# A change to a kernel

A Trainium2 kernel in raw Bass. Each change is traced through the code before it is run; then its result is given, and at the end why.

## The inputs

From the reference program:

~~~python
D_MODEL = 1024
BATCH = 1
SEQ = 128
DEPTH = 2
DEC_BATCH = 1
DEC_SEQ = 512
PAST_LEN = 256
GRID_W = 64
HEAD_DIM = 64
MIX_WIDTH = D_MODEL
GROUP_WIDTH = MIX_WIDTH // 4
GROUP_HEADS = GROUP_WIDTH // HEAD_DIM
GLA_HEADS = GROUP_HEADS
GLA_LOWRANK = 16
GLA_TAU = 16.0
GLA_CHUNK = 64
SWA_HEADS = GROUP_HEADS
SWA_KV_HEADS = 2
SWA_WINDOW = 128
SWA_BLOCK = 128
NA_HEADS = GROUP_HEADS
NA_KH = 8
NA_KW = 16
GDN_HEADS = GROUP_HEADS
GDN_CONV = 3
GDN_CHUNK = 64
D_FF = 2816
N_EXPERTS = 8
TOP_K = 2
D_FF_EXPERT = 1024
N_DENSE = (DEPTH + 1) // 2
N_MOE = DEPTH // 2
ROPE_BASE = 10000.0
CTX_BLOCK = 128
EPS = 1e-6
NEG_INF = -1e30
SWA_KV_WIDTH = SWA_KV_HEADS * HEAD_DIM
IN_SPLITS = [GROUP_WIDTH] * 4 + [GLA_LOWRANK] * 2 + [GROUP_WIDTH, SWA_KV_WIDTH, SWA_KV_WIDTH] + [GROUP_WIDTH] * 3 + [GROUP_WIDTH] * 4 + [GDN_HEADS] * 4
IN_COLS = sum(IN_SPLITS)
kernel_name = 'hybrid_parallel_heads_diffusion_step'
~~~

The reference program's inputs, by name, type and shape:

~~~text
x_prompt: float32 [1, 128, 1024]
x_sample: float32 [1, 512, 1024]
cache_swa_k: float32 [1, 2, 2, 256, 64]
cache_swa_v: float32 [1, 2, 2, 256, 64]
cache_na_k: float32 [1, 2, 4, 256, 64]
cache_na_v: float32 [1, 2, 4, 256, 64]
state_gla: float32 [1, 2, 2, 4, 64, 64]
state_gdn: float32 [1, 2, 2, 4, 64, 64]
c: float32 [1, 1024]
c_ctx: float32 [1024]
w_mod: float32 [2, 1024, 6144]
b_mod: float32 [2, 6144]
norm1_g: float32 [2, 1024]
norm2_g: float32 [2, 1024]
w_in: float32 [2, 1024, 3376]
w_out: float32 [2, 1024, 1024]
gla_wup: float32 [2, 2, 16, 256]
gla_bup: float32 [2, 2, 256]
gla_onorm: float32 [2, 64]
swa_qnorm: float32 [2, 64]
swa_knorm: float32 [2, 64]
swa_sink: float32 [2, 4]
na_qnorm: float32 [2, 64]
na_knorm: float32 [2, 64]
na_rpb: float32 [2, 4, 15, 31]
gdn_conv: float32 [2, 3, 768]
gdn_alog: float32 [2, 2, 4]
gdn_dtbias: float32 [2, 2, 4]
gdn_onorm: float32 [2, 64]
ffn_w1: float32 [1, 1024, 2816]
ffn_w3: float32 [1, 1024, 2816]
ffn_w2: float32 [1, 2816, 1024]
moe_router: float32 [1, 1024, 8]
moe_w1: float32 [1, 8, 1024, 1024]
moe_w3: float32 [1, 8, 1024, 1024]
moe_w2: float32 [1, 8, 1024, 1024]
~~~

## The kernel

This version passes the check below. Parts that the changes do not touch are left out, as marked.

~~~python
from contextlib import ExitStack
import numpy as np
import concourse.bass as bass
from concourse import mybir
F32 = mybir.dt.float32
BF16 = mybir.dt.bfloat16
F16 = mybir.dt.float16
ALU = mybir.AluOpType
ACT = mybir.ActivationFunctionType
AX = mybir.AxisListType
P = 128
D = 1024
KT = D // P
NP_TOK, NS_TOK = 128, 512
T = NP_TOK + NS_TOK
STREAMS = ((0, NP_TOK), (NP_TOK, T))
PIECES = ((0, 512), (512, T))
DEPTH = 2
L = 64
# ... lines 20 to 22 left out
FF = 2816
NE = 8
WCOL = 256
SLOT = KT * WCOL
NSLOT = 4
W_SCALE = 512.0
N_MOD, N_IN, N_OUT = 6 * D // WCOL, 12, D // WCOL
DENSE_ITEMS = FF // WCOL
EXPERT_ITEMS = 4
CAP = 128
# ... lines 33 to 37 left out
AQ, AK, AV, SMALL, AR, SQ, SK, NQ, NK, DQ, DK, DV, DR = 0, 2, 4, 6, 7, 9, 11, 12, 14, 16, 18, 20, 22
NBLK = 24
R_BETA, R_DEC = 32, (64, 96)
C_N1, C_N2, C_BMOD, C_BUP, C_AON, C_SQN, C_SKN, C_SINK, C_NQN, C_NKN, C_CONV, C_ALOG, C_DTB, C_DON, C_EPS, C_ONE, \
    C_ZERO = 0, 8, 16, 64, 68, 69, 70, 71, 75, 76, 77, 95, 96, 97, 98, 99, 100
NPAR = 101
OA, OB, OC, OD = 0, 2, 4, 6
def build(nc, A):
    with ExitStack() as ctx:
        def sb(name, shape, dt=F32):
            return ctx.enter_context(nc.sbuf_tensor(name, shape, dt))
        def sem(name):
            return ctx.enter_context(nc.semaphore(name))
        xT = sb("xT", [P, KT, T])
        hT = sb("hT", [P, KT, T])
        pj = sb("pj", [P, NBLK, T])
        vtok = sb("vtok", [P, 5, V_COLS])
        scan = sb("scan", [P, 8, T])
        ring = sb("ring", [P, NSLOT, SLOT])
        work = sb("work", [P, 20, 256])
        ident = sb("ident", [P, P])
        ones = sb("ones", [P, P])
        blk = sb("blk", [P, P])
        sel = sb("sel", [P, 4, P])
# ... lines 62 to 68 stand in the diff
        cv = sb("cv", [P, 2, V_COLS])
        st_a = [sb(f"st_a{s}", [P, 2, 2, L]) for s in range(2)]
        st_d = [sb(f"st_d{s}", [P, 2, 2, L]) for s in range(2)]
        par = sb("par", [P, DEPTH, NPAR])
        wup = sb("wup", [32, DEPTH, 4, P])
        cT = sb("cT", [P, KT, 2])
        mod = sb("mod", [P, 48, 2])
        s1 = sb("s1", [P, 2, KT, 2])
# ... lines 77 to 80 left out
        before = sb("before", [P, P], BF16)
        tokid = sb("tokid", [P, 5], F16)
        block_expert = sb("block_expert", [P, BLOCKS], mybir.dt.int32)
        ps = ctx.enter_context(nc.psum_tensor("ps", [P, 8 * 512], F32))
# ... lines 85 to 92 left out
        def pair(n):
            return ps[:, (n % 4) * 1024:(n % 4) * 1024 + T]
        def bank(n, w=512):
            return ps[:, n * 512:n * 512 + w]
# ... lines 97 to 101 left out
        def split_h(phase):
            region = pj[:, 16:24, :].rearrange("p a b -> p (a b)") if phase == "ffn" else scr
            return [x.rearrange("p (k t) -> p k t", k=KT) for x in halves(region, KT * T)]
# ... lines 105 to 117 left out
        w_used = sem("w_used")
        w_loaded += [sem(f"w_loaded{i}") for i in range(NSLOT, NRING)]
        x_loaded = [sem(f"x_loaded{i}") for i in range(2)]
# ... lines 121 to 131 stand in the diff
            gla_masked gla_copied gla_pm gla_state""".split()
        S = {n: sem(n) for n in names}
        block = ctx.enter_context(nc.Block())
        met = {"pe": 0, "dve": 0, "act": 0}
        def meet(who, eng):
            met[who] += 1
            eng.drain().then_inc(meeting, 1)
            eng.wait_ge(meeting, 3 * met[who])
        base_mod = [0, 0]
        base_in, base_out, base_ffn = [0, 0], [0, 0], [0, 0]
# ... lines 142 to 188 left out
        def split_hi(act, phase, n, shift=0, hshift=0):
            act.wait_ge(w_loaded[n % NSLOT], shift * 16 + 16 * uses(n))
            nc.scalar.mul(split_slot(phase, n)[0], ring[:, n % NSLOT, :], W_SCALE).then_inc(S["w_high"], 1)
            n_hi["act"] += 1
        def split_lo(dve, phase, n, shift=0, hshift=0):
            n_hi["dve"] += 1
            dve.wait_ge(S["w_high"], hshift + n_hi["dve"])
            nc.vector.scalar_tensor_tensor(split_slot(phase, n)[1], ring[:, n % NSLOT, :], W_SCALE,
                                           split_slot(phase, n)[0], ALU.mult, ALU.subtract).then_inc(w_used, 1)
        def split_act(act, phase):
            hi, lo = split_h(phase)
            for a in range(0, KT, 4):
                nc.scalar.copy(hi[:, a:a + 4, :], hT[:, a:a + 4, :]).then_inc(S["h_high"], 1)
        def split_dve(dve, phase):
            hi, lo = split_h(phase)
            for a in range(0, KT, 4):
                n_h["dve"] += 1
                dve.wait_ge(S["h_high"], n_h["dve"])
                nc.vector.tensor_tensor(lo[:, a:a + 4, :], hT[:, a:a + 4, :], hi[:, a:a + 4, :], ALU.subtract)
            dve.drain().then_inc(S["h_low"], 1)
        def split_pe(pe):
            n_h["pe"] += 1
            pe.wait_ge(S["h_low"], n_h["pe"])
        n_h = {"dve": 0, "pe": 0}
        def sigmoid(act, l, out, x, scale=1.0):
# ... lines 214 to 241 left out
        def mod_dve(dve, l):
# ... lines 243 to 258 left out
            for w, c in ((0, C_N1), (1, C_N2)):
                nc.vector.scalar_tensor_tensor(s1[:, w], mod[:, 24 * w + 8:24 * w + 16, :], 1.0,
                                               par[:, l, c:c + 8].unsqueeze(2).to_broadcast([P, 8, 2]),
                                               ALU.add, ALU.mult)
            meet("dve", dve)
        def mod_act(act, l):
# ... lines 265 to 312 stand in the diff
        HALF = N_PROD // 2
        vt = vtok[:, :, :].rearrange("p a b -> p (a b)")
        tail = wk[:, 2 * SLOT:2 * SLOT + T]
        gla_dl = wk[:, 2 * SLOT + T:2 * SLOT + T + 40].rearrange("p (e a) -> p e a", e=4)
# ... lines 317 to 327 left out
        def product_pe(pe, l, j):
            hp = split_h("mix")
            if j >= 2:
                pe.wait_ge(S["prod_free_a" if j % 2 else "prod_free_v"], l * HALF + j // 2)
            if j < NBLK:
                n, m = base_in[l] + j // 2, slice(j % 2 * P, j % 2 * P + P)
                pe.wait_ge(w_used, n + 1)
# ... lines 335 to 340 stand in the diff
                h, t = divmod(j - NBLK, 5)
                n, at, c1 = base_in[l] + N_IN + h, slice(t * P, t * P + P), (WCOL, V_COLS - WCOL)[h]
                pe.wait_ge(w_used, n + 1)
                w = w3k(split_slot("mix", n))
# ... lines 345 to 347 left out
            mm.then_inc(S["prod_ready"], 1)
# ... lines 349 to 353 left out
        def decay_pe(pe, l, d):
            if d == 0:
                pe.wait_ge(S["prod_free_v"], l * HALF + 1)
            else:
                pe.wait_ge(S["decay_read"], 2 * l + 1)
# ... lines 359 to 363 left out
        def decay_dve(dve, l, d):
# ... lines 365 to 369 left out
            dve.drain().then_inc(S["decay_read"], 1)
            z = zrows[:, 2 * d:2 * d + 2]
            nc.vector.scalar_tensor_tensor(z, decay[d], 2.0, z, ALU.mult, ALU.subtract).then_inc(S["decay_in"], 1)
        def decay_act(act, l):
# ... lines 374 to 376 left out
            nc.scalar.activation(gla_buf, gla_buf, ACT.Ln, bias=par[:, l, C_ONE:C_ONE + 1],
                                 scale=1.0).then_inc(S["decay_ln"], 1)
# ... lines 379 to 388 left out
        def decay_last_act(act, l):
            act.wait_ge(S["decay_scanned"], l + 1)
            for d in range(2):
                nc.scalar.activation(gla_dl[:, 2 * d:2 * d + 2], decay[d][:, :, (L - 1 if d == 0 else 0)::L], ACT.Exp,
                                     bias=par[:, l, C_ZERO:C_ZERO + 1], scale=1.0 / 16)
        rates = pj[:, SMALL, :]
# ... lines 395 to 576 left out
        def n_ln_act(act, l, i):
            act.wait_ge(S["front_sum"], 6 * l + 5 + i)
            for b in range(2):
                ins = nc.scalar.activation((vrow + [tail])[2 * i + b], pair(2 + b), ACT.Ln, bias=par[:, l, C_EPS:C_EPS + 1],
                                           scale=1.0 / L)
# ... lines 582 to 613 left out
        def conv_exp_act(act, l, q):
            act.wait_ge(S["conv_ready"], 3 * l + q + 1)
            if q == 2:
                act.wait_ge(S["conv_sq"], 2 * l + 1)
            sigmoid(act, l, CONV_E[q], pj[:, 2 * q:2 * q + 2, :]).then_inc(S["conv_exp"], 1)
        def conv_silu_dve(dve, l, q):
# ... lines 620 to 623 left out
            if q < 2:
                nc.vector.tensor_tensor(y, x, x, ALU.mult).then_inc(S["conv_sq"], 1)
        def conv_sum_pe(pe, l, q):
            pe.wait_ge(S["conv_sq"], 2 * l + q + 1)
            if q == 0:
                pe.wait_ge(S["front_ln"], 6 * l + 6)
            else:
                pe.wait_ge(S["conv_r"], 2 * l + 1)
# ... lines 632 to 634 left out
            mm.then_inc(S["conv_sum"], 1)
        def conv_norm_act(act, l, q):
            act.wait_ge(S["conv_sum"], 2 * l + q + 1)
# ... lines 638 to 641 left out
            nc.scalar.activation(r, r, ACT.Exp, bias=par[:, l, C_ZERO:C_ZERO + 1], scale=-0.5).then_inc(S["conv_r"], 1)
        def conv_norm_dve(dve, l, q):
            dve.wait_ge(S["conv_r"], 2 * l + q + 1)
# ... lines 645 to 675 stand in the diff
                if j in (1, 2):
                    decay_pe(pe, l, j - 1)
# ... lines 678 to 684 left out
                    rope_pe(pe, l, j - 16)
                if 19 <= j <= 20:
# ... lines 687 to 694 stand in the diff
                if p % 2 == 0:
                    act.wait_ge(S["prod_ready"], l * N_PROD + p)
                    dst, src = product_out(p - 1)
                    nc.scalar.mul(dst, src, 1.0 / W_SCALE).then_inc(S["prod_free_a"], 1)
# ... lines 699 to 714 left out
                if p in (23, 25):
# ... lines 716 to 724 stand in the diff
            nc.vector.memset(st_d[0][:], 0.0)
            nc.vector.memset(hT[:, OA:OA + 2, :], 0.0)
            for p in range(1, N_PROD + 1):
                if p % 2 == 1:
                    dve.wait_ge(S["prod_ready"], l * N_PROD + p)
                    dst, src = product_out(p - 1)
                    nc.vector.tensor_scalar(dst, src, 1.0 / W_SCALE, None, ALU.mult).then_inc(S["prod_free_v"], 1)
# ... lines 732 to 746 left out
                if p == 4:
# ... lines 748 to 753 stand in the diff
                    s_apply_dve(dve, l)
# ... lines 755 to 764 left out
                if p in (24, 27):
# ... lines 766 to 774 stand in the diff
            for i, ob in enumerate((OA, OD)):
                x = hT[:, ob:ob + 2, :]
                sq = nc.vector.tensor_tensor(wk[:, 2 * i * T:(2 * i + 2) * T].rearrange("p (b t) -> p b t", b=2), x, x, ALU.mult)
            sq.then_inc(S["hn_sq"], 1)
            dve.wait_ge(S["hn_r"], l + 1)
# ... lines 780 to 794 left out
        def scan_out_pe(pe, l):
            meet("pe", pe)
            pe.wait_ge(S["hn_sq"], l + 1)
# ... lines 798 to 800 left out
            mm.then_inc(S["hn_sum"], 1)
            meet("pe", pe)
        def scan_out_act(act, l):
# ... lines 804 to 806 left out
            act.wait_ge(S["hn_sum"], l + 1)
# ... lines 808 to 811 left out
            nc.scalar.activation(r, r, ACT.Exp, bias=par[:, l, C_ZERO:C_ZERO + 1], scale=-0.5).then_inc(S["hn_r"], 1)
# ... lines 813 to 832 left out
        DVE_AT, ACT_AT = interleave(DVE_EARLY, DVE_LATE), interleave(ACT_EARLY, ACT_LATE)
# ... lines 834 to 842 stand in the diff
        def gbuf(w, n, size=512):
# ... lines 844 to 873 left out
            return x.rearrange("p (n two s) -> p n two s", two=2, s=2 ** v)[:, :, which, :]
# ... lines 875 to 880 stand in the diff
                    out = ps[64 * p:64 * p + 64, 7 * 512 + 128 + 8 * a:7 * 512 + 136 + 8 * a]
                    decays = ident[64:P, 64:P].rearrange("p (d x) -> p d x", d=2)[:, :, p:p + 3:2]
                    nc.tensor.matmul(out[:, 0:4].rearrange("p (d g) -> p d g", d=2), rates[64:P, at], decays,
                                     start=True, stop=True)
                    mm = nc.tensor.matmul(out[:, 4:8], rates[:, at], ident[:, R_BETA + p:R_BETA + p + 7:2],
                                          start=True, stop=True)
            mm.then_inc(S["gdn_cols"], 1)
# ... lines 888 to 908 stand in the diff
            nc.vector.tensor_tensor(c_egb, c_egc, c_beta, ALU.mult)
        def gdn_pe(pe, l, w, x):
            K, Q, V = ((lambda h, g, at, r=r: pj[h, r + g, at]) for r in (DK, DQ, DV))
            if x == "P":
                if w >= 2:
                    gdn_wait(pe, "gdn_el", l, w - 2, "s1")
# ... lines 915 to 971 left out
        def gdn_act(act, l, w, i, late):
            zero = par[:, l, C_ZERO:C_ZERO + 1]
            x = (LATE if late else EARLY)[i]
            if x == "P":
# ... lines 976 to 985 left out
                nc.scalar.activation(gbuf(w, G_E), gbuf(w, G_E), ACT.Exp, bias=zero, scale=-1.0).then_inc(S["gdn_cp"], 1)
            elif x[0] == "U" and x != "U0":
                gdn_wait(act, "gdn_mm", l, w, x)
                nc.scalar.copy(gbuf(w, G_US), gbank(w, 0)).then_inc(S["gdn_cp"], 1)
            elif x == "W":
                gdn_wait(act, "gdn_mm", l, w, "W")
                nc.scalar.copy(gbuf(w, G_W, 1024), ps[:, (4 * (w % 2) + 2) * 512:(4 * (w % 2) + 4) * 512]).then_inc(S["gdn_cp"], 1)
            elif x == "NQ":
                gdn_wait(act, "gdn_mm", l, w, "NQ")
                nc.scalar.mul(gbuf(w, G_N), gbank(w, 0), -1.0).then_inc(S["gdn_cp"], 1)
        def level(w, v):
# ... lines 997 to 1003 stand in the diff
            ident8 = eye.unsqueeze(1).to_broadcast([P, 8, L])
            def g8(n):
                return gbuf(w, n).rearrange("p (u c) -> p u c", u=8)
            if x == "P":
# ... lines 1008 to 1017 left out
                tt(g8(G_XT), ident8, g8(G_LV0), ALU.subtract).then_inc(S["gdn_el"], 1)
            elif x == "U0":
                gdn_wait(dve, "gdn_mm", l, w, "U0")
                tt(g8(G_X), ident8, gbank(w, 0).rearrange("p (u c) -> p u c", u=8), ALU.subtract).then_inc(S["gdn_el"], 1)
            elif x[0] == "U":
# ... lines 1023 to 1025 left out
                if v < 5:
                    ins = level(w, v + 1)
                if v == 1:
# ... lines 1029 to 1032 left out
                    tt(gbuf(w, G_QK), gbuf(w, G_QK), gbuf(w, G_E), ALU.mult).then_inc(S["gdn_el"], 1)
                elif v == 2:
                    kb = gbuf(w, G_KB, 1024).rearrange("p (d g n k c) -> p d k g n c", d=2, g=2, n=2, k=2)
                    for d in range(2):
                        tt(kb[:, d, 0], gdir4(gbank(w, 3), d), gcols(c_beta, w, d), ALU.mult)
                        ins = tt(kb[:, d, 1], gdir4(gbank(w, 2), d), gcols(c_egb, w, d), ALU.mult)
                    ins.then_inc(S["gdn_el"], 1)
                elif v == 3:
                    for d in range(2):
                        ins = tt(gdir4(gbuf(w, G_KE), d), gdir4(gbank(w, 2), d), gcols(c_kec, w, d), ALU.mult)
# ... lines 1043 to 1045 left out
                else:
                    for d in range(2):
                        ins = tt(gdir(gbuf(w, G_QD), d), gdir(gbuf(w, G_QD), d), pj[:, DQ:DQ + 2, gtok(w, d)], ALU.mult)
                    ins.then_inc(S["gdn_el"], 1)
            elif x[0] == "X":
                v = int(x[1])
                gdn_wait(dve, "gdn_mm", l, w, x)
                for d in range(2):
# ... lines 1054 to 1058 left out
                    ins = tt(y, y, blocks_of(gbank(w, 1)[:, 256 + 128 * d:384 + 128 * d], v), ALU.subtract)
# ... lines 1060 to 1063 left out
            elif x[0] == "C":
# ... lines 1065 to 1068 left out
                for d in range(2):
# ... lines 1070 to 1075 left out
                    ins = tt(o, o, gbank(w, 3)[:, 2 * L * d:2 * L * d + 2 * L].rearrange("p (g c) -> p g c", g=2), ALU.add)
# ... lines 1077 to 1159 left out
        def attn_dve(dve, l):
# ... lines 1161 to 1167 left out
            def logits(u):
# ... lines 1169 to 1179 left out
                else:
                    t = x["t"] - 1
                    bias = rpb[:, x["h"], 7 - 2 * t:15 - 2 * t, :].rearrange("p m c -> p (m c)")
# ... lines 1183 to 1210 left out
        def attn_act(act, l):
# ... lines 1212 to 1217 left out
            for u in range(NU + 1):
# ... lines 1219 to 1224 left out
                if u > 0:
# ... lines 1226 to 1230 left out
                    nc.scalar.copy(ptbuf(v)[:, 0:n], ps[:, 4 * 512:4 * 512 + n]).then_inc(S["pt_copied"], 1)
# ... lines 1232 to 1235 left out
        def out_pe(pe, l):
            hp = split_h("mix")
            for d in range(KT):
                n = base_out[l] + d // 2
                pe.wait_ge(w_used, n + 1)
                if d >= 4:
                    pe.wait_ge(S["out_free"], l * KT + d - 3)
                w = w3k(split_slot("mix", n))
                m = slice(d % 2 * P, d % 2 * P + P)
                for a, b in PIECES:
                    for k in range(KT):
# ... lines 1247 to 1259 stand in the diff
                                                     xT[:, d, a:b], ALU.mult, ALU.add)
            return ins
        def out_dve(dve, l):
            split_lo(dve, "mix", base_out[l])
            split_lo(dve, "mix", base_out[l] + 1)
            for d in range(KT):
                dve.wait_ge(S["out_ready"], l * KT + d + 1)
# ... lines 1267 to 1273 stand in the diff
        lg3 = wk[:, 0:5 * NE].rearrange("p (t e) -> p t e", t=5)
        ge3 = wk[:, 64:64 + 5 * NE].rearrange("p (t e) -> p t e", t=5)
# ... lines 1276 to 1310 left out
            j = 2 * t + c
            return (ring[:, j // 2, :] if j < 8 else hf[:, 0:SLOT])[:, D * (j % 2):D * (j % 2) + D]
# ... lines 1313 to 1318 stand in the diff
            for g in range(10):
                if g == 7:
# ... lines 1321 to 1333 left out
        def router_act(act):
            def copy(g):
                act.wait_ge(S["ht_ready"], g + 1)
                nc.scalar.copy(htok[:, g // 2, 512 * (g % 2):512 * (g % 2) + 512], bank(1 + g % 7)).then_inc(S["hrow_copied"], 1)
# ... lines 1338 to 1340 left out
            nc.scalar.activation(wk[:, 64:64 + 5 * NE], wk[:, 0:5 * NE], ACT.Exp,
                                 bias=par[:, 1, C_ZERO:C_ZERO + 1]).then_inc(S["rt_exp"], 1)
            for g in range(3, 10):
                copy(g)
        def router_dve(dve):
            tt, ts = nc.vector.tensor_tensor, nc.vector.tensor_scalar
# ... lines 1347 to 1370 left out
            blocks, base, end, t0 = (small[:, 32 + NE * j:40 + NE * j] for j in range(4))
# ... lines 1372 to 1581 left out
        def moe_act(act):
# ... lines 1583 to 1605 left out
            for t in range(5):
                act.wait_ge(y_back[t], 32)
                nc.scalar.activation(ybuf(t, 0), ybuf(t, 0), ACT.Identity, bias=par[:, 1, C_ZERO:C_ZERO + 1],
                                     scale=gates[:, t:t + 1]).then_inc(S["y_scaled"], 1)
# ... lines 1610 to 1613 left out
        def hid_dve(dve, q):
            dve.wait_ge(S["hd_high"], q + 1)
            hi, lo = (x.rearrange("p c s -> p (c s)") for x in hid_buf(q))
            nc.vector.tensor_tensor(lo, bank(6 + q % 2)[:, 0:256], hi, ALU.subtract).then_inc(S["hd_low"], 1)
        def moe_dve(dve):
# ... lines 1619 to 1639 left out
            for t in range(5):
# ... lines 1641 to 1646 left out
                nc.vector.tensor_tensor(y, y, xtok[:, t, :], ALU.add).then_inc(S["y_summed"], 1)
        def act_buf(i):
# ... lines 1649 to 1663 stand in the diff
        def down_pe(pe, n, item, q0):
            pe.wait_ge(w_used, n + 1)
            pe.wait_ge(S["hid_ready"], 2 * item + 2)
            w = w3k(split_slot("ffn", n), 2)
            hid = act_buf(item)
            for d in range(KT):
                q = q0 + d
                pe.wait_ge(S["f_free"], q - 3)
# ... lines 1672 to 1676 left out
        def up_act(act, item, q0):
            for c in range(2):
# ... lines 1679 to 1682 left out
                sigmoid(act, 0, pj[:, 12 + c, :], pair(q), 1.0 / W_SCALE).then_inc(S["f_exp"], 1)
        def up_dve(dve, item, q0):
            hi, lo = act_buf(item)
            for c in range(2):
# ... lines 1687 to 1689 left out
                nc.vector.scalar_tensor_tensor(e, pair(q), 1.0 / W_SCALE, e, ALU.mult,
                                               ALU.mult).then_inc(S["f_free"], 1)
                dve.drain()
                dve.wait_ge(S["f_ready"], q + 2)
                nc.vector.scalar_tensor_tensor(e, pair(q + 1), 1.0 / W_SCALE, e, ALU.mult,
                                               ALU.mult).then_inc(S["f_free"], 1)
                dve.drain()
# ... lines 1697 to 1706 stand in the diff
                split(n, None)
            up(0, 0, 0)
            split(4, 4)
            for i in range(DENSE_ITEMS):
# ... lines 1711 to 1722 left out
                    down(i, q, 2 + 3 * i)
# ... lines 1724 to 1741 stand in the diff
            return [("ffn", base_ffn[l] + n) for n in range(2)] if l == 0 else []
        def moe_sp(sp):
# ... lines 1744 to 1747 left out
            sp.wait_ge(w_used, base_ffn[1])
# ... lines 1749 to 1808 left out
        def _(pool):
            for l in range(DEPTH):
# ... lines 1811 to 1814 left out
                pool.wait_ge(S["proj_done"], l + 1)
# ... lines 1816 to 1828 left out
        def _(pe):
            pe.wait_ge(c_loaded, 32)
            meet("pe", pe)
# ... lines 1832 to 1838 stand in the diff
                attn_pe(pe, l)
                split_pe(pe)
                out_pe(pe, l)
                norm_pe(pe, 2 * l + 1)
                if l == 1:
# ... lines 1844 to 1850 stand in the diff
            act.wait_ge(c_loaded, 32)
            nc.scalar.preload_act_table_set("natural_log_exp_and_others")
            nc.scalar.activation(cE[:], cT[:], ACT.Exp, bias=par[:, 0, C_ZERO:C_ZERO + 1], scale=-1.0)
            meet("act", act)
            for l in range(DEPTH):
# ... lines 1856 to 1875 stand in the diff
            dve.wait_ge(c_loaded, 32)
            meet("dve", dve)
            nc.vector.tensor_scalar(cE[:], cE[:], 1.0, None, ALU.add)
# ... lines 1879 to 1883 left out
            for l in range(DEPTH):
# ... lines 1885 to 1892 stand in the diff
                in_dve(dve, l)
# ... lines 1894 to 1897 left out
                attn_dve(dve, l)
# ... lines 1899 to 1910 stand in the diff
    def bits(m):
        return (m * 0x3F80).astype(np.uint16)
# ... lines 1913 to 1915 left out
    sel = np.zeros((P, 4, P))
# ... lines 1917 to 1934 left out
    c["incl"] = np.broadcast_to(inc[:, :, None, :], (P, 2, 2, L))
    lv = []
    for s in (1, 2, 4, 8, 16, 32):
# ... lines 1938 to 1944 stand in the diff
    cs = np.clip(col - 8, 0, L - 16)
    m = ((col[None, :] >= cs[:, None]) & (col[None, :] < cs[:, None] + 16))[f]
    c["nmask"] = np.stack([m * 1.0, np.where(m, 0.0, NEG)], 1)
# ... lines 1948 to 1987 left out
    par = np.zeros((P, DEPTH, NPAR), f32)
# ... lines 1989 to 2046 left out
    return tuple(np.ascontiguousarray(a) for a in out)
~~~

## The check

Each version is built for the chip and then run in the instruction-level simulator with its race detector on. The run must end, and the outputs must be finite and agree with the reference within bounds. A version can fail by a data race, a semaphore race, a deadlock, NaN or inf, wrong values, a read of memory that it has not written, or a refusal by the build. The simulator fills memory that was never written with NaN and refuses most reads of bytes that still belong to an earlier tile. The race detector takes semaphore waits and drains, with what follows from them, as order. Queue order serves between TensorE's matmuls and transposes, except in the row-tile case below; on another engine it does not order a compute instruction's write after an earlier compute instruction's read, whatever the distance. It also counts as data races, when nothing orders them, two engines on one PSUM bank and 32-partition quadrant, reads included; two matmuls from different row tiles of one tiling mode into one bank and quadrant; and two Pool instructions in which different Q7 cores both read or both write the same 16 partitions, the cores being counted from each operand's start partition. A wait on an engine's compute instruction covers its earlier compute instructions. Most reads of SBUF or PSUM bytes last written under another tensor's name are refused, padding included.

## Change 1, to the kernel above

~~~diff
--- before.py
+++ after.py
@@ -62,7 +62,8 @@
         rot = sb("rot", [P, P])
         cmask = sb("cmask", [P, 2, T], BF16)
         incl = sb("incl", [P, 2, 2, L], BF16)
-        lvl = sb("lvl", [P, 6, 2, 2, L], BF16)
+        lvl = sb("lvl", [P, 6, 2, L], BF16)
+        gcol_sb = sb("gcol_sb", [P, 384])
         swamask = sb("swamask", [P, 3 * P])
         nmask = sb("nmask", [P, 2, L])
         ck = sb("ck", [P, 3, PAST])
@@ -121,11 +122,12 @@
         y_back = [sem(f"y_back{i}") for i in range(5)]
         meeting = sem("meeting")
         names = """front_sq front_sum front_r decay_ready decay_read decay_in decay_ln blocks_ready ht_ready
+            sq_ready sq_free xs_ready hi_ready hk_ready
             m_high m_used m_done s_ready e_ready t_ready hd_high hd_low xt_ready xg_high xg_low
             y_free y_stored oh_ready tab_mm tab_ready xk_mm xk_free diag_ready rt_logits rt_shift rt_exp rt_chosen
             rt_rank slots_ready hrow_copied hrow_stored y_scaled y_summed c_padded row_in row_exp row_scanned
-            spread_ready spread_free_v spread_free_a conv_sq conv_sum conv_r ssq_in ssq_out rstd_ready
-            normed_v prod_ready prod_free_v prod_free_a hn_sq hn_sum hn_r w_high h_high h_low proj_done
+            spread_ready spread_free_v spread_free_a conv_sq conv_sum conv_r ssq_out rstd_ready
+            prod_ready prod_free_v prod_free_a hn_sq hn_sum hn_r w_high h_high h_low proj_done
             conv_ready conv_exp gate_exp rope_ready rope_out sc_ready lg_ready p_ready pn_ready pt_ready
             pt_copied pv_ready pv_free mixer_a_done mixer_d_done rpb_loaded out_ready out_free f_ready
             f_free f_exp hid_ready out_stored states_out new_kv cache_in attn_done gdn_cols gdn_cols_in gdn_cols_ex gdn_mm gdn_el gdn_cp front_ln rope_free decay_scanned gla_exp gla_front gla_pf
@@ -265,48 +267,67 @@
             for _ in range(4):
                 meet("act", act)
         rstd = wk[:, 2 * SLOT:2 * SLOT + T]
-        def norm_dve(dve, call, early):
+        def sq_buf(call, k):
+            return pj[:, 14 + k % 2, :] if call == 2 else hT[:, k % 2, :]
+        def ssq(call):
+            return hT[:, 7 if call == 2 else 2, :]
+        def square_act(act, call, k):
+            if k >= 2:
+                act.wait_ge(S["sq_free"], KT * call + k - 1)
+            nc.scalar.activation(sq_buf(call, k), xT[:, k, :], ACT.Square, bias=par[:, 0, C_ZERO:C_ZERO + 1],
+                                 scale=1.0).then_inc(S["sq_ready"], 1)
+        def square_sum_dve(dve, call, k):
+            dve.wait_ge(S["sq_ready"], KT * call + k + 1)
+            if k == 0:
+                ins = nc.vector.tensor_copy(ssq(call), sq_buf(call, 0))
+            else:
+                dve.wait_ge(S["sq_free"], KT * call + k)
+                ins = nc.vector.tensor_tensor(ssq(call), ssq(call), sq_buf(call, k), ALU.add)
+            ins.then_inc(S["sq_free"], 1)
+        def norm_pe(pe, call):
+            pe.wait_ge(S["sq_free"], KT * (call + 1))
+            for a, b in PIECES:
+                mm = nc.tensor.matmul(pair(0)[:, a:b], ones[:, :], ssq(call)[:, a:b], start=True, stop=True)
+            mm.then_inc(S["ssq_out"], 1)
+        def norm_act(act, call, l, before_it, after_it):
             w = call % 2
-            for k in range(0, KT, 2):
-                nc.vector.tensor_tensor(hT[:, k:k + 2, :], xT[:, k:k + 2, :], xT[:, k:k + 2, :],
-                                        ALU.mult).then_inc(S["ssq_in"], 1)
-            for phase, n in early:
-                split_lo(dve, phase, n)
-            dve.wait_ge(S["rstd_ready"], call + 1)
-            for k in range(0, KT + 2, 2):
-                if k < KT:
-                    nc.vector.tensor_tensor(hT[:, k:k + 2, :], xT[:, k:k + 2, :],
-                                            rstd.unsqueeze(1).to_broadcast([P, 2, T]), ALU.mult).then_inc(S["normed_v"], 1)
-                if k > 0:
-                    dve.wait_ge(S["normed_v"], call * (KT // 2) + k // 2)
-                    for s, (a, b) in enumerate(STREAMS):
-                        nc.vector.tensor_scalar(hT[:, k - 2, a:b], hT[:, k - 2, a:b], s1[:, w, k - 2, s:s + 1],
-                                                mod[:, 24 * w + k - 2, s:s + 1], ALU.mult, ALU.add)
-            meet("dve", dve)
-        def norm_pe(pe, call):
-            for k in range(KT):
-                if k % 2 == 0:
-                    pe.wait_ge(S["ssq_in"], call * (KT // 2) + k // 2 + 1)
-                for a, b in PIECES:
-                    mm = nc.tensor.matmul(pair(0)[:, a:b], ones[:, :], hT[:, k, a:b],
-                                          start=(k == 0), stop=(k == KT - 1))
-            mm.then_inc(S["ssq_out"], 1)
-            meet("pe", pe)
-        def norm_act(act, call, l, early):
-            w = call % 2
-            for phase, n in early:
+            for phase, n in before_it:
                 split_hi(act, phase, n)
             act.wait_ge(S["ssq_out"], call + 1)
             nc.scalar.activation(rstd, pair(0), ACT.Ln, bias=par[:, l, C_EPS:C_EPS + 1], scale=1.0 / D)
             act.drain()
             nc.scalar.activation(rstd, rstd, ACT.Exp, bias=par[:, l, C_ZERO:C_ZERO + 1],
                                  scale=-0.5).then_inc(S["rstd_ready"], 1)
-            for k in range(1, KT, 2):
-                act.wait_ge(S["normed_v"], call * (KT // 2) + k // 2 + 1)
+            out = hT if call == 3 else split_h("ffn" if w else "mix")[0]
+            for k in range(KT):
+                act.wait_ge(S["xs_ready"], KT * call + k + 1)
                 for s, (a, b) in enumerate(STREAMS):
-                    nc.scalar.activation(hT[:, k, a:b], hT[:, k, a:b], ACT.Identity,
-                                         bias=mod[:, 24 * w + k, s:s + 1], scale=s1[:, w, k, s:s + 1])
-            meet("act", act)
+                    ins = nc.scalar.activation(out[:, k, a:b], hT[:, k, a:b], ACT.Identity,
+                                               bias=mod[:, 24 * w + k, s:s + 1], scale=1.0)
+                ins.then_inc(S["hi_ready"], 1)
+            for phase, n in after_it:
+                split_hi(act, phase, n)
+        def norm_dve(dve, call, before_it, after_it):
+            w = call % 2
+            for phase, n in before_it:
+                split_lo(dve, phase, n)
+            dve.wait_ge(S["rstd_ready"], call + 1)
+            hi, lo = split_h("ffn" if w else "mix")
+            for k in range(KT + 1):
+                if k < KT:
+                    for s, (a, b) in enumerate(STREAMS):
+                        ins = nc.vector.scalar_tensor_tensor(hT[:, k, a:b], xT[:, k, a:b], s1[:, w, k, s:s + 1], rstd[:, a:b],
+                                                             ALU.mult, ALU.mult)
+                    ins.then_inc(S["xs_ready"], 1)
+                if k > 0 and call < 3:
+                    dve.wait_ge(S["hi_ready"], KT * call + k)
+                    for s, (a, b) in enumerate(STREAMS):
+                        ins = nc.vector.scalar_tensor_tensor(lo[:, k - 1, a:b], hT[:, k - 1, a:b],
+                                                             mod[:, 24 * w + k - 1, s:s + 1], hi[:, k - 1, a:b],
+                                                             ALU.add, ALU.subtract)
+                    ins.then_inc(S["hk_ready"], 1)
+            for phase, n in after_it:
+                split_lo(dve, phase, n)
         ORDER = (SMALL, AQ, AQ + 1, AK, AK + 1, AV, AV + 1, SQ, SQ + 1, SK, NQ, NQ + 1, NK, NK + 1,
                  DQ, DQ + 1, DK, DK + 1, DV, DV + 1, AR, AR + 1, DR, DR + 1)
         N_PROD = NBLK + 10
@@ -335,6 +356,8 @@
                 w = w3k(split_slot("mix", n))
                 for a, b in PIECES:
                     for k in range(KT):
+                        if j == 0 and a == 0:
+                            pe.wait_ge(S["hk_ready"], 2 * KT * l + k + 1)
                         mm = mm3(pair(j % 2)[:, a:b], [x[:, k, m] for x in w], [x[:, k, a:b] for x in hp],
                                  k == 0, k == KT - 1)
             else:
@@ -645,31 +668,30 @@
             for b in (2 * q, 2 * q + 1):
                 x = pj[:, DQ + b, :]
                 nc.vector.scalar_tensor_tensor(x, x, L ** -0.5 if q == 0 else 1.0, cv_t(b), ALU.mult, ALU.mult)
-        def spread_pe(pe, l):
-            pe.wait_ge(S["prod_free_v"], HALF * (l + 1))
-            pe.wait_ge(S["prod_free_a"], HALF * (l + 1))
-            pe.wait_ge(S["conv_r"], 2 * l + 2)
-            pe.wait_ge(S["row_scanned"], l + 1)
-            for n in range(2):
-                if n:
-                    pe.wait_ge(S["spread_free_v"], 4 * l + 2)
-                    pe.wait_ge(S["spread_free_a"], 4 * l + 2)
-                for j in range(4):
-                    r, rows_ = (R_BETA, 8) if n == 0 else (R_DEC[j // 2], 4)
-                    for a, b in PIECES:
-                        mm = nc.tensor.matmul(pair(j)[:, a:b], sel[r:r + rows_, j, :], rates[r:r + rows_, a:b],
-                                              start=True, stop=True)
-                mm.then_inc(S["spread_ready"], 1)
-            pe.wait_ge(S["spread_free_v"], 4 * l + 4)
-            pe.wait_ge(S["spread_free_a"], 4 * l + 4)
+        SPREADS = ((R_DEC[0], 4, 0), (R_DEC[1], 4, 2), (R_BETA, 8, 0), (R_BETA, 8, 2))
+        def spread_pe(pe, l, n):
+            if n == 0:
+                pe.wait_ge(S["conv_r"], 2 * l + 2)
+            elif n == 1:
+                pe.wait_ge(S["prod_free_v"], HALF * (l + 1))
+                pe.wait_ge(S["prod_free_a"], HALF * (l + 1))
+            else:
+                pe.wait_ge(S["spread_free_v"], 4 * l + n - 1)
+                pe.wait_ge(S["spread_free_a"], 4 * l + n - 1)
+            r, rows_, j0 = SPREADS[n]
+            for j in range(2):
+                for a, b in PIECES:
+                    mm = nc.tensor.matmul(pair(j + (0 if n % 2 else 2))[:, a:b], sel[r:r + rows_, j0 + j, :], rates[r:r + rows_, a:b],
+                                          start=True, stop=True)
+            mm.then_inc(S["spread_ready"], 1)
         def spread_dve(dve, l, n):
-            dve.wait_ge(S["spread_ready"], 2 * l + n + 1)
-            for j in range(0, 4, 2):
-                nc.vector.tensor_copy(scan[:, 4 - 4 * n + j, :], pair(j)).then_inc(S["spread_free_v"], 1)
+            if n == 0:
+                dve.wait_ge(S["prod_ready"], (l + 1) * N_PROD)
+            dve.wait_ge(S["spread_ready"], 4 * l + n + 1)
+            nc.vector.tensor_copy(scan[:, 2 * n, :], pair(0 if n % 2 else 2)).then_inc(S["spread_free_v"], 1)
         def spread_act(act, l, n):
-            act.wait_ge(S["spread_ready"], 2 * l + n + 1)
-            for j in range(1, 4, 2):
-                nc.scalar.copy(scan[:, 4 - 4 * n + j, :], pair(j)).then_inc(S["spread_free_a"], 1)
+            act.wait_ge(S["spread_ready"], 4 * l + n + 1)
+            nc.scalar.copy(scan[:, 2 * n + 1, :], pair(1 if n % 2 else 3)).then_inc(S["spread_free_a"], 1)
         def in_pe(pe, l):
             for j in range(N_PROD):
                 product_pe(pe, l, j)
@@ -687,8 +709,14 @@
                     n_sum_pe(pe, l, j - 19)
                 if j in (22, 24):
                     conv_sum_pe(pe, l, (j - 22) // 2)
-            spread_pe(pe, l)
-            cols_pe(pe, l)
+                if j == 6:
+                    cols_pe(pe, l)
+                if j == 30:
+                    spread_pe(pe, l, 0)
+            for n in range(1, 4):
+                spread_pe(pe, l, n)
+            pe.wait_ge(S["spread_free_v"], 4 * l + 4)
+            pe.wait_ge(S["spread_free_a"], 4 * l + 4)
             meet("pe", pe)
         def in_act(act, l):
             for p in range(1, N_PROD + 1):
@@ -716,9 +744,10 @@
                     conv_norm_act(act, l, (p - 23) // 2)
                 if p in (20, 21, 23):
                     conv_exp_act(act, l, {20: 0, 21: 1, 23: 2}[p])
-            spread_act(act, l, 0)
-            spread_act(act, l, 1)
-            cols_act(act, l)
+                if p == 9:
+                    cols_act(act, l)
+            for n in range(4):
+                spread_act(act, l, n)
             meet("act", act)
         def in_dve(dve, l):
             nc.vector.memset(st_a[0][:], 0.0)
@@ -748,6 +777,8 @@
                     rates_scan_dve(dve, l)
                 if p == 6:
                     decay_scan_dve(dve, l)
+                if p == 7:
+                    cols_dve(dve, l)
                 if p == 11:
                     s_square_dve(dve, l)
                 if p == 16:
@@ -766,9 +797,8 @@
                     conv_norm_dve(dve, l, (p - 24) // 3)
             nc.vector.memset(hT[:, OD:OD + 2, :], 0.0)
             dve.drain().then_inc(S["new_kv"], 1)
-            spread_dve(dve, l, 0)
-            spread_dve(dve, l, 1)
-            cols_dve(dve, l)
+            for n in range(4):
+                spread_dve(dve, l, n)
             meet("dve", dve)
         def scan_out_dve(dve, l):
             meet("dve", dve)
@@ -834,9 +864,8 @@
         def gdn_wait(eng, kind, l, w, name):
             at = {"gdn_mm": PE_AT, "gdn_el": DVE_AT, "gdn_cp": ACT_AT}[kind]
             eng.wait_ge(S[kind], l * len(at) + at[w, name])
-        csb = pj[:, 0, 0:80]
-        c_gc, c_end, c_last, c_beta, c_egc, c_kec, c_gl, c_egb = (pj[:, SMALL, 256 + 40 * j:296 + 40 * j] for j in range(8))
-        eye = pj[:, SMALL, 576:576 + L]
+        c_gc, c_end, c_last, c_beta, c_egc, c_kec, c_gl, c_egb = (gcol_sb[:, 40 * j:40 * j + 40] for j in range(8))
+        eye = gcol_sb[:, 320:320 + L]
         wave_b = [work[:, :, :].rearrange("p a b -> p (a b)"), hT[:, OB:OB + 4, :].rearrange("p a b -> p (a b)")]
         wave_a = ring[:, :, :].rearrange("p a b -> p (a b)")
         (G_E, G_QD, G_AT, G_LV0, G_LV1, G_X, G_XT, G_US, G_W, _, G_KB, _, G_QK, G_KE, G_N) = range(15)
@@ -875,6 +904,12 @@
         def blocks_of(x, v):
             return x.rearrange("p (n s) -> p n s", s=2 ** v)
         def cols_pe(pe, l):
+            pe.wait_ge(S["row_scanned"], l + 1)
+            pe.wait_ge(S["decay_read"], 2 * l + 2)
+            for j in range(4):
+                r, end = R_DEC[j // 2], (L - 1 if j < 2 else 0)
+                nc.tensor.matmul(bank(7)[:, 208 + 10 * j:218 + 10 * j], sel[r:r + 4, j, :], rates[r:r + 4, end::L],
+                                 start=True, stop=True)
             for a in range(10):
                 at = slice(a * L, a * L + L)
                 for p in range(2):
@@ -888,21 +923,17 @@
         def cols_dve(dve, l):
             tt = nc.vector.tensor_tensor
             dve.wait_ge(S["gdn_cols"], l + 1)
-            nc.vector.tensor_copy(csb, ps[:, 7 * 512 + 128:7 * 512 + 208])
             tt(eye, incl[:, 0, 0], incl[:, 1, 0], ALU.mult)
-            dve.wait_ge(S["spread_free_a"], 4 * l + 4)
-            last = c_last.rearrange("p (a e) -> p e a", e=4)
-            nc.vector.tensor_copy(last[:, 0:2], scan[:, 0:2, L - 1::L])
-            nc.vector.tensor_copy(last[:, 2:4], scan[:, 2:4, 0::L])
-            dve.drain()
-            cs = csb.rearrange("p (a e) -> p a e", e=8)
+            last = bank(7)[:, 208:248].rearrange("p (e a) -> p a e", e=4)
+            nc.vector.tensor_copy(c_last.rearrange("p (a e) -> p a e", e=4), last)
+            cs = bank(7)[:, 128:208].rearrange("p (a e) -> p a e", e=8)
             nc.vector.tensor_copy(c_gc.rearrange("p (a e) -> p a e", e=4), cs[:, :, 0:4])
             nc.vector.tensor_copy(c_beta.rearrange("p (a e) -> p a e", e=4), cs[:, :, 4:8])
-            tt(c_end.rearrange("p (a e) -> p a e", e=4), c_last.rearrange("p (a e) -> p a e", e=4), cs[:, :, 0:4], ALU.subtract)
-            dve.drain().then_inc(S["gdn_cols_in"], 1)
+            dve.drain()
+            tt(c_end, c_last, c_gc, ALU.subtract).then_inc(S["gdn_cols_in"], 1)
         def cols_act(act, l):
             act.wait_ge(S["gdn_cols_in"], l + 1)
-            nc.scalar.activation(pj[:, SMALL, 416:536], pj[:, SMALL, 256:376], ACT.Exp,
+            nc.scalar.activation(gcol_sb[:, 160:280], gcol_sb[:, 0:120], ACT.Exp,
                                  bias=par[:, l, C_ZERO:C_ZERO + 1]).then_inc(S["gdn_cols_ex"], 1)
         def cols_end_dve(dve, l):
             dve.wait_ge(S["gdn_cols_ex"], l + 1)
@@ -997,7 +1028,7 @@
             tt = nc.vector.tensor_tensor
             return tt(gbuf(w, (G_LV0, G_LV1)[v % 2]).rearrange("p (d u c) -> p d u c", d=2, u=4),
                       gbuf(w, G_AT).rearrange("p (d u c) -> p d u c", d=2, u=4),
-                      lvl[:, v, :, 0, :].unsqueeze(2).to_broadcast([P, 2, 4, L]), ALU.mult)
+                      lvl[:, v, :, :].unsqueeze(2).to_broadcast([P, 2, 4, L]), ALU.mult)
         def gdn_dve(dve, l, w, i, late):
             tt = nc.vector.tensor_tensor
             x = (LATE if late else EARLY)[i]
@@ -1247,13 +1278,15 @@
                         mm = mm3(pair(d)[:, a:b], [x[:, k, m] for x in w], [x[:, k, a:b] for x in hp],
                                  k == 0, k == KT - 1)
                 mm.then_inc(S["out_ready"], 1)
-            meet("pe", pe)
         def out_act(act, l):
-            for i in range(N_OUT):
-                if i >= 2:
-                    act.wait_ge(S["out_ready"], l * KT + 2 * (i - 1))
-                split_hi(act, "mix", base_out[l] + i)
-            meet("act", act)
+            split_hi(act, "mix", base_out[l])
+            split_hi(act, "mix", base_out[l] + 1)
+            for d in range(KT):
+                if d in (1, 3):
+                    act.wait_ge(S["out_ready"], l * KT + d + 1)
+                    split_hi(act, "mix", base_out[l] + 2 + d // 2)
+                act.wait_ge(S["out_free"], l * KT + d + 1)
+                square_act(act, 2 * l + 1, d)
         def residual(d, src, g):
             for s, (a, b) in enumerate(STREAMS):
                 ins = nc.vector.scalar_tensor_tensor(xT[:, d, a:b], src[:, a:b], mod[:, g + d, s:s + 1],
@@ -1267,7 +1300,9 @@
                 residual(d, pair(d), 16).then_inc(S["out_free"], 1)
                 if d % 2 and d // 2 + 2 < N_OUT:
                     split_lo(dve, "mix", base_out[l] + d // 2 + 2)
-            meet("dve", dve)
+                if d:
+                    square_sum_dve(dve, 2 * l + 1, d - 1)
+            square_sum_dve(dve, 2 * l + 1, KT - 1)
         flat = pj[:, :, :].rearrange("p a b -> p (a b)")
         vt = vtok[:, :, :].rearrange("p a b -> p (a b)")
         hf = hT[:, :, :].rearrange("p a b -> p (a b)")
@@ -1313,6 +1348,8 @@
         def router_pe(pe):
             for t in range(5):
                 for k in range(KT):
+                    if t == 0:
+                        pe.wait_ge(S["hi_ready"], 3 * KT + k + 1)
                     mm = nc.tensor.matmul(ps[:, t * NE:(t + 1) * NE], hT[:, k, t * P:(t + 1) * P], rt[:, k, :],
                                           start=(k == 0), stop=(k == KT - 1))
             mm.then_inc(S["rt_logits"], 1)
@@ -1649,15 +1686,18 @@
             return w3k(halves(pj[:, 8 + 2 * (i % 2):10 + 2 * (i % 2), :].rearrange("p a b -> p (a b)"), 2 * T), 2)
         def up_pe(pe, n, q0):
             hp = split_h("ffn")
-            pe.wait_ge(w_used, n + 2)
             w = [w3k(split_slot("ffn", n + i)) for i in range(2)]
             for c in range(2):
                 for i in range(2):
                     q = q0 + 2 * c + i
                     if q >= 4:
                         pe.wait_ge(S["f_free"], q - 3)
+                    if c == 0:
+                        pe.wait_ge(w_used, n + i + 1)
                     for a, e in PIECES:
                         for k in range(KT):
+                            if q == 0 and a == 0:
+                                pe.wait_ge(S["hk_ready"], KT + k + 1)
                             mm = mm3(pair(q)[:, a:e], [x[:, k, c * P:(c + 1) * P] for x in w[i]],
                                      [x[:, k, a:e] for x in hp], k == 0, k == KT - 1)
                     mm.then_inc(S["f_ready"], 1)
@@ -1697,10 +1737,15 @@
                 nc.vector.tensor_copy(hi[:, c, :], e)
                 dve.drain()
                 nc.vector.tensor_tensor(lo[:, c, :], e, hi[:, c, :], ALU.subtract).then_inc(S["hid_ready"], 1)
+        Q_LAST = 12 * DENSE_ITEMS - 8
         def down_dve(dve, q0):
             for d in range(KT):
                 dve.wait_ge(S["f_ready"], q0 + d + 1)
                 residual(d, pair(q0 + d), 40).then_inc(S["f_free"], 1)
+                if q0 == Q_LAST and d:
+                    square_sum_dve(dve, 2, d - 1)
+            if q0 == Q_LAST:
+                square_sum_dve(dve, 2, KT - 1)
             dve.drain()
         def ffn(up, down, split):
             for n in range(2, 4):
@@ -1724,18 +1769,18 @@
         def ffn_pe(pe, l):
             b = base_ffn[l]
             ffn(lambda i, q, n: up_pe(pe, b + n, q), lambda i, q, n: down_pe(pe, b + n, i, q), lambda *a: None)
-            meet("pe", pe)
         def ffn_dve(dve, l):
             ffn(lambda i, q, n: up_dve(dve, i, q), lambda i, q, n: down_dve(dve, q),
                 lambda n, after: split_lo(dve, "ffn", base_ffn[l] + n))
-            meet("dve", dve)
         def ffn_act(act, l):
             def split(n, after):
                 if after is not None:
                     act.wait_ge(S["f_ready"], after)
                 split_hi(act, "ffn", base_ffn[l] + n)
             ffn(lambda i, q, n: up_act(act, i, q), lambda *a: None, split)
-            meet("act", act)
+            for d in range(KT):
+                act.wait_ge(S["f_free"], Q_LAST + d + 1)
+                square_act(act, 2, d)
         def early_in(l):
             return [("mix", base_in[l] + n) for n in range(2)]
         def early_ffn(l):
@@ -1832,7 +1877,6 @@
             for l in range(DEPTH):
                 mod_pe(pe, l)
                 norm_pe(pe, 2 * l)
-                split_pe(pe)
                 in_pe(pe, l)
                 gdn_all_pe(pe, l)
                 scan_out_pe(pe, l)
@@ -1844,7 +1888,6 @@
                     router_pe(pe)
                     moe_pe(pe)
                 else:
-                    split_pe(pe)
                     ffn_pe(pe, l)
         @block.scalar
         def _(act):
@@ -1856,20 +1899,20 @@
                 mod_act(act, l)
                 if l == 0:
                     act.wait_ge(consts_loaded, 16 * N_CONST)
-                norm_act(act, 2 * l, l, early_in(l))
-                split_act(act, "mix")
+                    for k in range(KT):
+                        square_act(act, 0, k)
+                norm_act(act, 2 * l, l, early_in(l)[0:1], early_in(l)[1:2])
                 in_act(act, l)
                 gdn_all_act(act, l)
                 scan_out_act(act, l)
                 attn_act(act, l)
                 split_act(act, "mix")
                 out_act(act, l)
-                norm_act(act, 2 * l + 1, l, early_ffn(l))
+                norm_act(act, 2 * l + 1, l, early_ffn(l)[0:1], early_ffn(l)[1:2])
                 if l == 1:
                     router_act(act)
                     moe_act(act)
                 else:
-                    split_act(act, "ffn")
                     ffn_act(act, l)
         @block.vector
         def _(dve):
@@ -1885,8 +1928,9 @@
                 mod_dve(dve, l)
                 if l == 0:
                     dve.wait_ge(consts_loaded, 16 * N_CONST)
-                norm_dve(dve, 2 * l, early_in(l))
-                split_dve(dve, "mix")
+                    for k in range(KT):
+                        square_sum_dve(dve, 0, k)
+                norm_dve(dve, 2 * l, early_in(l)[0:1], early_in(l)[1:2])
                 dve.drain().then_inc(S["proj_done"], 1)
                 if l > 0:
                     dve.wait_ge(S["states_out"], 80 * l)
@@ -1899,12 +1943,11 @@
                 split_dve(dve, "mix")
                 out_dve(dve, l)
                 dve.wait_ge(S["states_out"], 80 * (l + 1))
-                norm_dve(dve, 2 * l + 1, early_ffn(l))
+                norm_dve(dve, 2 * l + 1, early_ffn(l)[0:1], early_ffn(l)[1:2])
                 if l == 1:
                     router_dve(dve)
                     moe_dve(dve)
                 else:
-                    split_dve(dve, "ffn")
                     ffn_dve(dve, l)
 N_CONST = 16
 def constants():
@@ -1938,7 +1981,7 @@
         fwd = ((b // s) % 2 == 1) & (a // s == b // s - 1)
         bwd = ((a // s) % 2 == 1) & (b // s == a // s - 1)
         lv.append(np.stack([fwd, bwd], 1))
-    c["lvl"] = np.broadcast_to(np.stack(lv, 1)[:, :, :, None, :], (P, 6, 2, 2, L))
+    c["lvl"] = np.stack(lv, 1)
     q, k = i[:, None], np.arange(3 * P)[None, :] - P
     c["swamask"] = np.where(abs(q - k) <= P, 0.0, NEG)
     col = np.arange(L)
~~~

### Trace

1. Hunks in order.
- Buffers: `lvl` becomes [P,6,2,L], `gcol_sb` [P,384] is added. Semaphores: `sq_ready sq_free xs_ready hi_ready hk_ready` in, `ssq_in normed_v` out.
- Norm: squares on ScalarE into `sq_buf`, sums on VectorE into `ssq`, one ones-matmul per piece to `pair(0)`, `hi` written by ScalarE, `lo` by VectorE; the closing meets go.
- `product_pe`: `hk_ready` wait at j=0.
- Spreads: four groups of two pairs, `scan` slots 2n and 2n+1.
- `cols_*` move to j=6, p=7, p=9; c_* columns and `eye` move to `gcol_sb`; `cols_pe` gains four matmuls into bank 7.
- `level` indexes the smaller `lvl`.
- `out_*`, `ffn_*`: meets removed, squares and sums fused in.
- `router_pe`, `up_pe`: new waits; drivers: `split_*` calls removed; `constants`: new `lvl` shape.

2. Space and shapes. `lvl` shrinks by 6·2·64·2 = 1536 bytes per partition; `gcol_sb` adds 384·4 = 1536. The sum does not change. `np.stack(lv, 1)` of six [P,2,L] arrays gives (P,6,2,L), and `lvl[:, v, :, :].unsqueeze(2)` is [P,2,1,L], broadcast to [P,2,4,L]. This matches the new tile. `gcol_sb` needs 8·40 + 64 = 384 columns, exact.

3. Meets. One is removed on each of pe, dve and act in norm, out and ffn, so `3 * met[who]` stays balanced.

4. Square and sum counts, call 1. ScalarE k=2 waits `sq_free` 8+1 = 9, which is the sum of k=0; k=7 waits 14, the sum of k=5. VectorE k=3 waits `sq_ready` 12 and `sq_free` 11, its own previous sum. `norm_pe` waits 16. Could `hT[:, 0]` be overwritten while the attention split reads it? ScalarE waits `out_free` first, and that residual follows `split_dve`, which waited every `h_high`. Those reads are finished.

5. Deadlock in `out_*`? ScalarE: split 0 and 1; d=0 `out_free` 1, square 0; d=1 `out_ready` 2, split 2, `out_free` 2, square 1. VectorE d=1: residual, `split_lo` of 2, sum 0. ScalarE square 2 needs sum 0, which has run. At d=3 `split_lo` of 3 waits on ScalarE's split after square 2, which needs `out_free` 3, already given. PE at d=4 has its weight from `split_lo` of 2, and at d=6 from `split_lo` of 3. No cycle is formed.

6. Norm ordering. `xs_ready` 8·call+k+1 is waited by ScalarE, `hi_ready` 8·call+k by VectorE, `hk_ready` only for calls 0, 1 and 2. PE waits 2·8·l+k+1 for call 2l and 8+k+1 for call 1; both agree with those counts. `pair(0)` is rewritten only after `hk_ready`, which follows `rstd_ready` and so the Ln read. Router: `hi_ready` 24+k+1 for call 3, again after the Ln read.

7. Does `hT` stay intact until `lo` has read it? After hi7, ScalarE runs `split_hi` for later slots with no wait on `lo` of rows 6 and 7. If `split_slot("ffn", n)` lies in `hT`, a write would be unordered with these reads. The definition of `split_slot` is left out, so this remains open.

8. The meet after `ffn` also kept `mod_pe` of l=1 off PSUM still read by residuals. The waits in `mod_pe` are left out; ScalarE and VectorE themselves reach mod only after `f_free` and the drain.

9. Spreads. n=0 uses rows 64 into pairs 2 and 3, n=1 rows 96 into pairs 0 and 1, thus different banks. n=2 waits `spread_free_v` and `spread_free_a` 4l+1, the readers of pairs 2 and 3, and n=3 waits 4l+2. Row tile 32 thus reaches those banks only after a copy has waited on the earlier group. Nothing collides among the spreads.

10. `cols_pe` at j=6. It waits `row_scanned` l+1, from VectorE around p=5, then `decay_read` 2l+2. Prior products are complete enough: product 6 waits `prod_free_v` 3, i.e. p=1,3,5. VectorE p=7 waits `gdn_cols`, incremented after product 6, so no cycle in printed lines.

11. The new matmuls, by hand:
`r, end = R_DEC[j // 2], (L - 1 if j < 2 else 0)`
`nc.tensor.matmul(bank(7)[:, 208 + 10 * j:218 + 10 * j], sel[r:r + 4, j, :], rates[r:r + 4, end::L], ...)`
With `R_DEC = (64, 96)`: j=0 and j=1 read partitions 64–67, j=2 and j=3 partitions 96–99. Each has K=4 and M=128, so 32-row tiles at row positions 64 and 96, in one tiling mode. The outputs are columns 208–217, 218–227, 228–237 and 238–247 of bank 7, on all 128 partitions, so all four quadrants.

12. Is something between j=1 and j=2? The loop body holds only the matmul; no wait, no increment, no drain. Does TensorE queue order serve? The check excepts row tiles, and the Trainium skill's PSUM page says different row tiles cannot access one bank at the same time and that software must synchronise them; two TensorE writes from different row tiles of one mode into one bank × quadrant were measured to raise the collision error. Disjoint columns do not help, since the rule goes by bank and quadrant.

13. Did the former code have this? There j=0,1 went to pairs 0,1 and j=2,3 to pairs 2,3, with waits before the R_BETA round, so rows 64 and 96 never met in one bank. The old `last` came from `scan` in SBUF. The remaining matmuls of `cols_pe` take K=64 at row 64 and K=128, which are other modes; they are not the same-mode case. The new loop is what puts row tiles 64 and 96 together.

14. Remaining readers. `tt(c_end, c_last, c_gc, ALU.subtract)` follows a drain, and VectorE copies each take one PSUM input, so they are legal. `cols_act` reads `gcol_sb[:, 0:120]` after `gdn_cols_in`, all written by then.

15. Weighing. Steps 7 and 8 rest on unseen lines. Step 11 is on printed lines, on every schedule, in layer 0: j=1 and j=2 write bank 7 from row tiles 64 and 96 with nothing ordering them. The forecast is a data race reported as a PSUM bank conflict between these matmuls.

Verdict before the run: it fails with a data race (chance of passing: 8 in 100).

### Result

The version failed with a data race.

~~~text
PsumBankConflict: PSUM bank conflict (core 0): PE WRITE(ps) and the earlier PE WRITE(ps) both use PSUM bank 7, partitions 0-31, and nothing orders them: the earlier instruction is PE instruction #542 and engine PE is only synchronized with PE instructions through #444. PSUM collision: two Tensor Engine matmuls from different row tiles (stationary operands at SBUF partitions 64 and 96, tiling mode 32x128) write the same PSUM bank quadrant (partitions 0-127 and 0-127) without ordering. The PE array runs different row tiles of one tiling mode concurrently; on trn2 this is NRT error 1004 (PSUM_COLLISION) at 4 or more fp32 columns per matmul and silently wrong sums at 1-2 columns.
Prior Instruction I-2893 :  PE Matmult out=[dt.float32@ps_set+3802:[[4096, 128], [1, 10]]] in=[dt.float32@pj_set+986943:[[15360, 4], [64, 10]], dt.float32@sel_set+32896:[[512, 4], [1, 128]]] start_tensor_calc=True stop_tensor_calc=True tile_size=(32, 128) tile_position=(64, 0) 
Current Instruction I-2894 :  PE Matmult out=[dt.float32@ps_set+3812:[[4096, 128], [1, 10]]] in=[dt.float32@pj_set+1478400:[[15360, 4], [64, 10]], dt.float32@sel_set+49408:[[512, 4], [1, 128]]] start_tensor_calc=True stop_tensor_calc=True tile_size=(32, 128) tile_position=(96, 0) 
~~~

## Trying a fix

Steps 11 to 13 found this fault. PE instruction #542 (I-2893) is the j=1 matmul, row tile 64, columns 218-227; I-2894 is j=2, row tile 96, columns 228-237. Both write bank 7, and PE's known order stops at #444.

~~~diff
--- before.py
+++ after.py
@@ -908,4 +908,6 @@
             pe.wait_ge(S["decay_read"], 2 * l + 2)
             for j in range(4):
+                if j == 2:
+                    pe.drain()
                 r, end = R_DEC[j // 2], (L - 1 if j < 2 else 0)
                 nc.tensor.matmul(bank(7)[:, 208 + 10 * j:218 + 10 * j], sel[r:r + 4, j, :], rates[r:r + 4, end::L],
~~~

The drain completes both row-64 matmuls before either row-96 one starts, and the check counts drains as order. Columns, operands and semaphore counts stay the same, and no wait is added, so no deadlock can come from it. The printed spreads keep row tiles apart by bank or by a waited copy. The remaining risk is a second, hidden fault around the removed meets, where steps 7 and 8 rest on lines left out. Chance of passing: 68 in 100.

The patched version passed the check.

The run confirms that a drain between j=1 and j=2 satisfies the detector; the patched version was not run on a chip. The patch cures the fault: row tile 96 starts only after the row-64 matmuls are complete. It is wider than that one edge, since TensorE also finishes every earlier instruction there. The change's aim is kept.

## Why change 1 failed

The rule, in the message and in the Trainium skill's PSUM page, is that different row tiles of one tiling mode may not access one bank and quadrant at once, and queue order does not serve between them. Before the change, rows 64 and 96 went to different pairs, hence different banks. A chip would be harmed: the page reports error 1004 at 4 or more fp32 columns, and these matmuls write 10.

The trace in hindsight. Right cause. Steps 11 and 12 decided it, and they hold.

Recounted: `lvl` saves 1536 bytes and `gcol_sb` adds 1536; `gcol_sb` is 384 wide; the call 1 waits 9 and 14 and `norm_pe`'s 16 hold.

Step 13 is false in one part: the old `spread_pe` ran the R_BETA round first, at n=0, and its `if n:` waits stood before the R_DEC round, not before the R_BETA round. Its conclusion stands, since within the R_DEC round rows 64 and 96 still went to different pairs.

Steps 7 and 8 rest on left-out lines (`split_slot`, the waits of `mod_pe`). Step 10 rests partly on other left-out lines, and its row-scan position is approximate: it says around p=5, while the printed lines call `rates_scan_dve` under `if p == 4:`, which is earlier and leaves its conclusion standing. The patched version keeps the code of steps 7 and 8 and passed, so the check found no fault there.

To carry over. When several small-K matmuls are packed into one PSUM bank, list each one's operand start partition and K: two different row tiles of one tiling mode in the same bank and quadrant need a wait or a drain between them, whatever their columns.
